# A change to a kernel

A Trainium2 kernel in Tile for eight cores. Each change is traced through the code before it is run; then its result is given, and at the end why.

## The inputs

From the reference program:

~~~python
D_MODEL = 1024
BATCH = 1
SEQ = 1024
DEPTH = 2
GRID_W = 64
CTX_LEN = 256
W_CONV = D_MODEL
W_LRU = D_MODEL
W_EVEN = W_CONV + W_LRU
N_LRU_HEADS = 8
LRU_HEAD_DIM = W_LRU // N_LRU_HEADS
CONV_WIDTH = 31
CONV_PAD = (15, 15)
SHORT_CONV_WIDTH = 4
SHORT_CONV_PAD = (2, 1)
LRU_C = 8.0
W_POOL = 2 * D_MODEL
POOL_WINDOWS = (2, 4, 8, 16)
N_POOL_GROUPS = len(POOL_WINDOWS)
POOL_GROUP_DIM = W_POOL // N_POOL_GROUPS
N_EVEN = (DEPTH + 1) // 2
N_ODD = DEPTH // 2
RMS_EPS = 1e-6
LN_EPS = 1e-5
kernel_name = "hybrid_conv_rglru_pool_prefix_dit"
_drawn_inputs = setup_float32
def setup_float32(seed: int = 0) -> dict:
    key = jax.random.key(0)
    ks = jax.random.split(key, 32)
    f32 = jnp.float32
    def nrm(k, shape, s):
        return s * jax.random.normal(k, shape, f32)
    ua = jax.random.uniform(ks[20], (N_EVEN, 2, W_LRU), f32, 0.9, 0.999)
    pa = ua ** (1.0 / LRU_C)
    lam = jnp.log(pa) - jnp.log1p(-pa)
    return {
        "x": nrm(ks[0], (BATCH, SEQ, D_MODEL), 1.0),
        "c": nrm(ks[1], (BATCH, D_MODEL), 1.0),
        "ctx": nrm(ks[2], (BATCH, CTX_LEN, D_MODEL), 1.0),
        "c_ctx": nrm(ks[3], (D_MODEL,), 1.0),
        "norm_g": 1.0 + nrm(ks[4], (DEPTH, D_MODEL), 0.1),
        "mod_w": nrm(ks[5], (DEPTH, D_MODEL, 3 * D_MODEL), 0.5 * D_MODEL ** -0.5),
        "mod_b": nrm(ks[6], (DEPTH, 3 * D_MODEL), 0.02),
        "ev_w_in": nrm(ks[7], (N_EVEN, D_MODEL, 3 * W_CONV + 2 * W_LRU), D_MODEL ** -0.5),
        "ev_conv_w": nrm(ks[8], (N_EVEN, CONV_WIDTH, W_CONV), CONV_WIDTH ** -0.5),
        "ev_conv_b": nrm(ks[9], (N_EVEN, W_CONV), 0.02),
        "ev_ln_g": 1.0 + nrm(ks[10], (N_EVEN, W_CONV), 0.1),
        "ev_ln_b": nrm(ks[11], (N_EVEN, W_CONV), 0.02),
        "ev_sconv_w": nrm(ks[12], (N_EVEN, SHORT_CONV_WIDTH, W_LRU), SHORT_CONV_WIDTH ** -0.5),
        "ev_sconv_b": nrm(ks[13], (N_EVEN, W_LRU), 0.02),
        "ev_w_r": nrm(ks[14], (N_EVEN, 2, N_LRU_HEADS, LRU_HEAD_DIM, LRU_HEAD_DIM), LRU_HEAD_DIM ** -0.5),
        "ev_b_r": nrm(ks[15], (N_EVEN, 2, W_LRU), 0.02),
        "ev_w_i": nrm(ks[16], (N_EVEN, 2, N_LRU_HEADS, LRU_HEAD_DIM, LRU_HEAD_DIM), LRU_HEAD_DIM ** -0.5),
        "ev_b_i": nrm(ks[17], (N_EVEN, 2, W_LRU), 0.02),
        "ev_lam": lam,
        "ev_w_out": nrm(ks[18], (N_EVEN, W_EVEN, D_MODEL), W_EVEN ** -0.5),
        "od_w_in": nrm(ks[21], (N_ODD, D_MODEL, 2 * W_POOL), D_MODEL ** -0.5),
        "od_w_grp": nrm(ks[22], (N_ODD, N_POOL_GROUPS, POOL_GROUP_DIM, POOL_GROUP_DIM), POOL_GROUP_DIM ** -0.5),
        "od_scale": 1.0 + nrm(ks[23], (N_ODD, W_POOL), 0.1),
        "od_w_out": nrm(ks[24], (N_ODD, W_POOL, D_MODEL), W_POOL ** -0.5),
        "final_g": 1.0 + nrm(ks[25], (D_MODEL,), 0.1),
    }
def setup_float32(seed=0):
    import zlib
    import numpy as np
    out = dict(_drawn_inputs(seed))
    spreads = {}
    factors = {'ctx': 9.584,
     'ev_conv_b': 8.0,
     'ev_ln_g': 6.256,
     'ev_ln_b': 32.485,
     'ev_b_r': 51.438,
     'ev_b_i': 25.016,
     'od_scale': 3.492}
    for name, (base, spread) in spreads.items():
        noise = np.random.default_rng([zlib.crc32(name.encode()), seed]).standard_normal(out[name].shape)
        drawn = base * np.exp(spread * noise) if base else spread * noise
        out[name] = __import__('jax').numpy.asarray(drawn.astype(out[name].dtype))
    for name, factor in factors.items():
        out[name] = (out[name] * factor).astype(out[name].dtype)
    return out
def setup_inputs():
    return {k: jnp.asarray(v).astype(jnp.bfloat16) for k, v in setup_float32(0).items()}
~~~

## The kernel

This version passes the check below. Lines that stand in the diff are not repeated here, as marked.

~~~python
import numpy as np
import ml_dtypes
from concourse import mybir
import concourse.bass as bass
from concourse.libnrt import PhysicalAddress, logical_to_physical_core_id
from concourse.kernels.custom_comms.operand import get_peer_info
BF = mybir.dt.bfloat16
F = mybir.dt.float32
AF = mybir.ActivationFunctionType
OP = mybir.AluOpType
ALL = ("core_a", "core_b", "hbm")
GROUPS = [list(range(8))]
def input_shard_spec():
    return {
        "x": (None, ALL, None),
        "ctx": (None, ALL, None),
        "mod_w": (None, None, ALL),
        "mod_b": (None, ALL),
        "ev_conv_w": (None, None, ALL),
        "ev_conv_b": (None, ALL),
        "ev_sconv_w": (None, None, ALL),
        "ev_sconv_b": (None, ALL),
        "ev_w_r": (None, None, ALL, None, None),
        "ev_w_i": (None, None, ALL, None, None),
        "ev_b_r": (None, None, ALL),
        "ev_b_i": (None, None, ALL),
        "ev_lam": (None, None, ALL),
    }
def _constants():
    ident = np.zeros((128, 144), np.float32)
    ident[np.arange(128), 8 + np.arange(128)] = 1.0
    mask = np.zeros((128, 32), np.float32)
    mask[np.arange(128), np.arange(128) % 32] = 1.0
    early = np.concatenate([ident, mask], axis=1)
    pools = []
    for w in (2, 4, 8, 16):
        m = np.zeros((128, 128), np.float32)
        for t in range(128):
            r, s = divmod(t, 64)
            lo, hi = max(s - w // 2, 0), min(s + w // 2, 64)
            m[r * 64 + lo:r * 64 + hi, t] += 1.0 / (hi - lo)
            m[t, t] -= 1.0
        pools.append(m)
    late = np.concatenate(pools, axis=1)
    return early.astype(ml_dtypes.bfloat16), late.astype(ml_dtypes.bfloat16)
def kernel(tc, ins, outs):
    engines = {mybir.EngineType.PE, mybir.EngineType.Activation, mybir.EngineType.DVE,
               mybir.EngineType.Pool, mybir.EngineType.SP}
    with tc.manual_schedule(engines=engines):
        _emit(tc, ins, outs)
def _emit(tc, ins, outs):
    nc = tc.nc
    V, S, P, T, Q = nc.vector, nc.scalar, nc.gpsimd, nc.tensor, nc.sync
    out = outs[0]
    ins = {k: v[tuple(slice(None) for _ in v.shape)] for k, v in ins.items()}
    early_np, late_np = _constants()
    early_d = nc.inline_tensor(early_np, name="c_early")
    late_d = nc.inline_tensor(late_np, name="c_late")
    sb = tc.sbuf_pool(name="sb", bufs=1)
    pool = sb.__enter__()
    se = tc.sbuf_pool(name="se", bufs=1)
    cur = [se.__enter__()]
    def keep(shape, dt, name, tag=None):
        return pool.tile(shape, dt, name=name, tag=tag or name)
    def tile(shape, dt, name, tag=None):
        return cur[0].tile(shape, dt, name=name, tag=tag or name)
    DEP = mybir.DependencyInfo(mybir.DependencyClass.Sync, mybir.DependencyReason.DATA)
    def after(inst, marker):
        tc.add_manual_dep(inst.ins, marker.ins.name, DEP, reason="DMA queue order")
        return inst
    modv = [keep([128, 8, 6], F, "modv%d" % l) for l in range(2)]
    hT = tile([128, 8, 8, 128], BF, "hT")
    hcT = tile([128, 8, 256], BF, "hcT")
    ucT = keep([128, 8, 128], BF, "ucT")
    ybT = keep([128, 8, 128], BF, "ybT")
    sgaT = keep([128, 8, 128], BF, "sgaT")
    coll = tc.collective(replica_groups=GROUPS, sems=10,
                         shared_outs=[t[:] for t in (modv[0], modv[1], hT, hcT, ucT, ybT, sgaT)])
    cc = coll.__enter__()
    sems = list(cc.sems)
    def gather(dst, src, pat):
        sem = sems.pop(0)
        inc = cc.remote_dma_broadcast_einops(dst, src, remote_sem=sem, repeat=pat)
        cc.wait_inc(sem, inc, acquire=[dst])
    def alltoall(dst, src, pat):
        sem = sems.pop(0)
        inc = cc.remote_dma_broadcast_einops(dst, src, remote_sem=sem, rearrange=pat)
        cc.wait_inc(sem, inc, acquire=[dst])
    psum = tc.psum_pool(name="ps", bufs=1)
    pp = psum.__enter__()
    def bank2(name, dt=F):
        return pp.tile([128, 1024 if dt == F else 2048], dt, name=name, tag="A", bufs=2)
    def bank1(name, dt=F):
        return pp.tile([128, 512 if dt == F else 1024], dt, name=name, tag="B", bufs=4)
    rows_e = keep([16, 128], BF, "rows_e")
    rows_f = keep([22, 128], BF, "rows_f")
    cst = keep([128, 176], BF, "cst")
    ident = cst[:, 8:136]
# ... lines 99 to 111 stand in the diff
    P.dma_start(out=cwr[:], in_=ins["ev_conv_w"][0])
    rows_l = keep([12, 128], BF, "rows_l")
    P.dma_start(out=rows_l[0:1, :], in_=ins["ev_conv_b"])
    P.dma_start(out=rows_l[1:5, :], in_=ins["ev_sconv_w"][0])
    P.dma_start(out=rows_l[5:6, :], in_=ins["ev_sconv_b"])
    P.dma_start(out=rows_l[6:8, :], in_=ins["ev_b_r"][0])
    P.dma_start(out=rows_l[8:10, :], in_=ins["ev_b_i"][0])
    P.dma_start(out=rows_l[10:12, :], in_=ins["ev_lam"][0])
    pid = nc.sync.partition_id()
    VA, VG, GA, XB, GB = range(5)
    win = tile([128, 5, 8, 128], BF, "win")
    def load_win(b):
        return Q.dma_start(
            out=win[:, b],
            in_=ins["ev_w_in"][0][:, bass.ds(pid * 128 + b * 1024, 128)].rearrange("(k p) c -> p k c", p=128))
    load_win(XB)
    Q.dma_start(out=ct[:], in_=ins["ctx"][0])
    eps_t = keep([128, 2], F, "eps_t")
    V.memset(eps_t[:, 0:1], 1e-6)
    V.memset(eps_t[:, 1:2], 1e-5)
    ones = keep([128, 128], BF, "ones")
    V.memset(ones[:], 1.0 / 1024)
    one1 = keep([128, 128], BF, "one1")
    V.memset(one1[:], 1.0)
    xbp = tile([128, 1028], BF, "xbp")
    xcp = tile([128, 260], BF, "xcp")
    V.memset(xbp[:, 0:2], 0.0)
    V.memset(xbp[:, 1026:1028], 0.0)
    V.memset(xcp[:, 0:2], 0.0)
    V.memset(xcp[:, 258:260], 0.0)
    Xg = tile([128, 4, 264], BF, "Xg")
    V.memset(Xg[:, :, 0:4], 0.0)
    V.memset(Xg[:, :, 260:264], 0.0)
    pe_ = bank1("ps_rows_e", BF)
    T.transpose(pe_[:, 0:16], rows_e[:], ident[0:16, 0:16])
    scv = tile([128, 8, 2], BF, "scv")
    S.activation(scv[:].rearrange("p k v -> p v k"), pe_[:, 0:16].rearrange("p (v k) -> p v k", v=2), AF.Silu)
    pf_ = bank1("ps_rows_f", BF)
    T.transpose(pf_[:, 0:22], rows_f[:], ident[0:22, 0:22])
    ve = keep([128, 22], F, "ve")
    V.tensor_copy(ve[:], pf_[:, 0:22])
    g_n = ve[:, 0:16].rearrange("p (l k) -> p l k", l=2)
    mb = ve[:, 16:22].rearrange("p (l j) -> p l j", l=2)
    def mod_mine(l, mw):
        ps = bank1("ps_mod%d" % l)
        for j in range(3):
            for k in range(8):
                T.matmul(ps[:, 2 * j:2 * j + 2], lhsT=mw[:, k, j * 128:(j + 1) * 128], rhs=scv[:, k, :],
                         start=(k == 0), stop=(k == 7))
        mine = keep([128, 6], F, "modm%d" % l)
        mk = V.tensor_tensor(out=mine[:].rearrange("p (j v) -> p j v", v=2),
                             in0=ps[:, 0:6].rearrange("p (j v) -> p j v", v=2),
                             in1=mb[:, l].unsqueeze(2).broadcast_to([128, 3, 2]), op=OP.add)
        gather(modv[l][:], mine[:], "R p f -> S p R f")
        return mk
    def mod_all(l):
        mv = modv[l][:].rearrange("p r (j v) -> p (r j) v", v=2)
        sc = keep([128, 8, 2], F, "mods%d" % l)
# ... lines 170 to 180 stand in the diff
    rx = rstd_of(ssx[:], 1024, 0, "rx")
    xn = tile([128, 1024], BF, "xn", "t1")
# ... lines 183 to 205 stand in the diff
            mk = S.activation(o, i_, AF.Identity, scale=sc0[:, k, 0:1], bias=mv0[:, k, 0:1])
            gather(hT[:, k - 1:k + 1], hmine[:, k - 1:k + 1], "R p k f -> S p k R f")
# ... lines 208 to 236 stand in the diff
    pmat = keep([128, 4, 128], BF, "pmat")
    Q.dma_start(out=pmat[:].rearrange("p a b -> p (a b)"), in_=late_d[:, :])
    odu = keep([128, 4, 8, 512], BF, "odu")
    for g in range(4):
        for h in range(2):
# ... lines 242 to 247 stand in the diff
    for g in range(4):
        for i in range(4):
            T.matmul(wps[32 * i:32 * i + 32, g * 34:(g + 1) * 34], lhsT=cwr[:, 32 * g:32 * g + 32],
                     rhs=cst[0:31, 8 + i - 3:8 + i - 3 + 34], start=True, stop=True, tile_position=(0, 32 * i))
    vl = keep([128, 12], F, "vl")
# ... lines 253 to 283 stand in the diff
        for g in range(2):
            c0 = 32 * (2 * b + g)
            for i in range(4):
                T.matmul(pss[b][32 * i:32 * i + 32, g * 256:(g + 1) * 256].rearrange("p (r n) -> p r n", r=8),
                         lhsT=win[:, blk, k, c0:c0 + 32], rhs=hT[:, k, :, 32 * i:32 * i + 32],
                         start=(k == 0 and g == 0), stop=(k == 7), tile_position=(0, 32 * i), skip_group_check=True)
    for kp in range(4):
        for k in (2 * kp, 2 * kp + 1):
# ... lines 292 to 301 stand in the diff
        if h == 0:
# ... lines 303 to 309 stand in the diff
    for h in range(2):
        for k in range(4):
            T.matmul(ps_u[:, h * 512:(h + 1) * 512], lhsT=sdiag[:, k], rhs=xbp[:, k + 512 * h:k + 512 * h + 512],
                     start=(k == 0), stop=(k == 3))
# ... lines 314 to 321 stand in the diff
    m_ = [tile([128, 1280], F, "m%d" % d) for d in range(2)]
    rt = [tile([128, 1280], BF, "rt%d" % d) for d in range(2)]
    def gate_x(d, wi):
        px = bank2("ps_g%d%d" % (d, wi))
        for h in range(2):
            T.matmul(px[:, h * 512:(h + 1) * 512], lhsT=wri[:, wi, d],
                     rhs=u[:, 256 + h * 512:256 + (h + 1) * 512], start=True, stop=True)
        S.activation((tr, ti)[wi][d][:, 256:1280], px[:], AF.Tanh, scale=0.5,
                     bias=bhalf[:, 2 * wi + d:2 * wi + d + 1])
    def gate_c(wi):
        pc = bank1("ps_gc%d" % wi)
        for d in range(2):
            T.matmul(pc[:, d * 256:d * 256 + 256], lhsT=wri[:, wi, d], rhs=u[:, 0:256], start=True, stop=True)
        for d in range(2):
# ... lines 336 to 354 stand in the diff
    for k in range(4):
        T.matmul(ps_uc[:, 0:256], lhsT=sdiag[:, k], rhs=xcp[:, k:k + 256], start=(k == 0), stop=(k == 3))
# ... lines 357 to 387 stand in the diff
            s = 15 + 4 * q - j + 3
            for g in range(4):
# ... lines 390 to 503 stand in the diff
    sl_ = tc.sbuf_pool(name="sl", bufs=1, reuse_waits="tile")
    cur[0] = sl_.__enter__()
    odg = tile([128, 4, 8, 512], BF, "odg")
    wgrp = tile([128, 4, 4, 512], BF, "wgrp")
    odout = tile([128, 16, 1024], BF, "odout")
    def load_out(q):
        stream(odout[:, 2 * q:2 * q + 2], ins["od_w_out"][0, q * 256:(q + 1) * 256, :])
    for g in range(4):
        for h in range(2):
            stream(odg[:, g, 4 * h:4 * h + 4], ins["od_w_in"][0, 512 * h:512 * h + 512, 2048 + g * 512:2048 + (g + 1) * 512])
        stream(wgrp[:, g], ins["od_w_grp"][0, g])
        if g >= 1:
            load_out(2 * g - 2)
            load_out(2 * g - 1)
    load_out(6)
    load_out(7)
    psum2 = tc.psum_pool(name="ps2", bufs=1, reuse_waits="tile")
    pq = psum2.__enter__()
# ... lines 522 to 536 stand in the diff
        V.tensor_copy(us[g][:], ps[:])
    def st_pool(g):
        ps = bk("ps_d%d" % g)
        for c in range(4):
            T.matmul(ps[:, c * 128:(c + 1) * 128], lhsT=us[g][:, c * 128:(c + 1) * 128], rhs=pmat[:, g],
                     start=True, stop=True)
        dts[g] = tile([128, 4, 128], BF, "dt%d" % g)
        V.tensor_copy(dts[g][:].rearrange("p a b -> p (a b)"), ps[:])
    def st_g(g):
        ps = zin(1, g)
        sgs[g] = tile([128, 512], BF, "sg%d" % g)
        S.activation(sgs[g][:], ps[:], AF.Silu)
    def st_grp(g):
        ps = bk("ps_y%d" % g)
        for k in range(4):
# ... lines 552 to 567 stand in the diff
                T.matmul(ps_f[:, h * 512:(h + 1) * 512], lhsT=yts[g][:, c], rhs=odout[:, 4 * g + c, h * 512:(h + 1) * 512],
                         start=(g == 0 and c == 0), stop=(g == 3 and c == 3), skip_group_check=True)
# ... lines 570 to 598 stand in the diff
    def lanes(src, dst):
        peer = get_peer_info(src, dst)
# ... lines 601 to 607 stand in the diff
            others = [(q, *lanes(core_of(arm, q), arm.pa)) for q in range(1, 8)]
            close = [o for o in others if o[0] < 4]
# ... lines 610 to 625 stand in the diff
    coll2.__exit__(None, None, None)
    psum2.__exit__(None, None, None)
    sl_.__exit__(None, None, None)
    sb.__exit__(None, None, None)
~~~

## The check

Each version is built for the chip and then run in the instruction-level simulator with its race detector on. The run must end, and the outputs must be finite and agree with the reference within bounds. A version can fail by a data race, a semaphore race, a deadlock, NaN or inf, wrong values, a read of memory that it has not written, or a refusal by the build. The simulator fills memory that was never written with NaN and refuses most reads of bytes that still belong to an earlier tile. Tile gives a tile its slot at its first write; tiles of one tag take their slots in the order in which the code first writes them, while other ready work may be reordered; a deadlock over slots is found when the kernel is built.

## Change 1, to the kernel above

~~~diff
--- before.py
+++ after.py
@@ -99,13 +99,15 @@
     xt = keep([128, 1024], BF, "xt")
     mw0 = tile([128, 8, 384], BF, "mw0", "mw")
     ct = tile([32, 1024], BF, "ct")
+    def load_mw0(eng, h):
+        eng.dma_start(out=mw0[:, 4 * h:4 * h + 4],
+                      in_=ins["mod_w"][0, 512 * h:512 * h + 512].rearrange("(k p) c -> p k c", p=128))
     Q.dma_start(out=rows_e[0:8, :], in_=ins["c"].rearrange("o (k p) -> (o k) p", p=128))
-    S.dma_start(out=xt[:], in_=ins["x"][0])
+    load_mw0(S, 0)
     Q.dma_start(out=rows_e[8:16, :], in_=ins["c_ctx"].rearrange("(k p) -> k p", p=128))
     S.dma_start(out=cst[:], in_=early_d[:, :])
-    for h in range(2):
-        Q.dma_start(out=mw0[:, 4 * h:4 * h + 4],
-                    in_=ins["mod_w"][0, 512 * h:512 * h + 512].rearrange("(k p) c -> p k c", p=128))
+    load_mw0(Q, 1)
+    S.dma_start(out=xt[:], in_=ins["x"][0])
     Q.dma_start(out=rows_f[0:16, :], in_=ins["norm_g"].rearrange("l (k p) -> (l k) p", p=128))
     Q.dma_start(out=rows_f[16:22, :], in_=ins["mod_b"].rearrange("l (k p) -> (l k) p", p=128))
     cwr = tile([31, 128], BF, "cwr")
@@ -170,11 +172,14 @@
         V.scalar_tensor_tensor(out=sc[:], in0=mv[:, 8:16], scalar=1.0,
                                in1=g_n[:, l].unsqueeze(2).broadcast_to([128, 8, 2]), op0=OP.add, op1=OP.mult)
         return mv, sc
+    warm = keep([128, 1], F, "warm")
+    def preload(func):
+        S.activation(warm[:], eps_t[:, 0:1], func)
     def rstd_of(ssq, n, eps, name, parts=128):
         r = keep([128, 1], F, name)
-        S.activation(r[0:parts], ssq, AF.Sqrt, scale=1.0 / n, bias=eps_t[0:parts, eps:eps + 1])
-        V.reciprocal(r[0:parts], r[0:parts])
+        S.activation(r[0:parts], ssq, AF.Abs_reciprocal_sqrt, scale=1.0 / n, bias=eps_t[0:parts, eps:eps + 1])
         return r
+    preload(AF.Abs_reciprocal_sqrt)
     junk = keep([128, 1024], BF, "junk")
     ssx = tile([128, 1], F, "ssx")
     S.activation(junk[:], xt[:], AF.Square, accum_out=ssx[:])
@@ -183,23 +188,26 @@
     V.tensor_scalar(out=xn[:], in0=xt[:], scalar1=rx[:], scalar2=None, op0=OP.mult)
     mk = mod_mine(0, mw0)
     after(load_win(VG), mk)
-    xps = bank1("xps", BF)
-    for k in range(8):
-        T.transpose(xps[:, k * 128:(k + 1) * 128], xn[:, k * 128:(k + 1) * 128], ident)
+    xps = [bank1("xps%d" % b, BF) for b in range(2)]
+    for k in range(8):
+        T.transpose(xps[k % 2][:, (k // 2) * 128:(k // 2 + 1) * 128], xn[:, k * 128:(k + 1) * 128], ident)
     junk2 = tile([32, 1024], BF, "junk2", "t0")
     ssc = tile([32, 1], F, "ssc")
     S.activation(junk2[:], ct[:], AF.Square, accum_out=ssc[:])
     rc = rstd_of(ssc[:], 1024, 0, "rc", 32)
     cn = tile([32, 1024], BF, "cn", "t2")
     V.tensor_scalar(out=cn[:], in0=ct[:], scalar1=rc[0:32], scalar2=None, op0=OP.mult)
-    cps = bank1("cps", BF)
-    for k in range(8):
-        T.transpose(cps[:, k * 32:(k + 1) * 32], cn[:, k * 128:(k + 1) * 128], ident[0:32, 0:32])
+    cps = [bank1("cps%d" % b, BF) for b in range(2)]
+    for k in range(8):
+        T.transpose(cps[k % 2][:, (k // 2) * 32:(k // 2 + 1) * 32], cn[:, k * 128:(k + 1) * 128], ident[0:32, 0:32])
+    ps_w = bank2("ps_w")
+    for j in range(8):
+        T.matmul(ps_w[:, 0:512], lhsT=ident, rhs=xt[:, 0:512], start=True, stop=True)
     mv0, sc0 = mod_all(0)
     hmine = tile([128, 8, 128], BF, "hmine", "t3")
     for k in range(8):
         o = hmine[:, k].rearrange("p (i n) -> p i n", i=4)
-        i_ = xps[:, k * 128:(k + 1) * 128].rearrange("p (n i) -> p i n", i=4)
+        i_ = xps[k % 2][:, (k // 2) * 128:(k // 2 + 1) * 128].rearrange("p (n i) -> p i n", i=4)
         if k % 2 == 0:
             V.tensor_scalar(out=o, in0=i_, scalar1=sc0[:, k, 0:1], scalar2=mv0[:, k, 0:1], op0=OP.mult, op1=OP.add)
         else:
@@ -208,29 +216,33 @@
     after(load_win(VA), mk)
     cmine = tile([128, 8, 32], BF, "cmine")
     for k in range(8):
-        i_ = cps[:, k * 32:(k + 1) * 32]
+        i_ = cps[k % 2][:, (k // 2) * 32:(k // 2 + 1) * 32]
         if k % 2 == 0:
             V.tensor_scalar(out=cmine[:, k], in0=i_, scalar1=sc0[:, k, 1:2], scalar2=mv0[:, k, 1:2], op0=OP.mult, op1=OP.add)
         else:
-            S.activation(cmine[:, k], i_, AF.Identity, scale=sc0[:, k, 1:2], bias=mv0[:, k, 1:2])
+            mk = S.activation(cmine[:, k], i_, AF.Identity, scale=sc0[:, k, 1:2], bias=mv0[:, k, 1:2])
     gather(hcT[:].rearrange("p k (r f) -> p k r f", r=8), cmine[:], "R p k f -> S p k R f")
     wri = tile([128, 2, 2, 128], BF, "wri")
     Q.dma_start(out=wri[:, 0], in_=ins["ev_w_r"][0, :, 0].rearrange("k i j -> i k j"))
     Q.dma_start(out=wri[:, 1], in_=ins["ev_w_i"][0, :, 0].rearrange("k i j -> i k j"))
-    load_win(GB)
-    load_win(GA)
+    after(load_win(GB), mk)
     mw1 = tile([128, 8, 384], BF, "mw1", "mw")
     Q.dma_start(out=mw1[:], in_=ins["mod_w"][1].rearrange("(k p) c -> p k c", p=128))
+    load_win(GA)
     rows_m = keep([32, 128], BF, "rows_m")
     Q.dma_start(out=rows_m[0:8, :], in_=ins["ev_ln_g"].rearrange("o (k p) -> (o k) p", p=128))
     Q.dma_start(out=rows_m[8:16, :], in_=ins["ev_ln_b"].rearrange("o (k p) -> (o k) p", p=128))
     Q.dma_start(out=rows_m[16:32, :], in_=ins["od_scale"].rearrange("o (k p) -> (o k) p", p=128))
     flow = []
     def stream(dst, src):
-        d = Q.dma_start(out=dst, in_=src.rearrange("(k p) c -> p k c", p=128))
-        if len(flow) >= 2:
-            after(d, flow[-2])
-        flow.append(d)
+        rows = src.shape[0] // 2
+        for j in range(2):
+            n = rows // 128
+            d = Q.dma_start(out=dst[:, n * j:n * j + n],
+                            in_=src[rows * j:rows * j + rows].rearrange("(k p) c -> p k c", p=128))
+            if len(flow) >= 4:
+                after(d, flow[-4])
+            flow.append(d)
     wout = keep([128, 16, 1024], BF, "wout")
     for q in range(8):
         stream(wout[:, 2 * q:2 * q + 2], ins["ev_w_out"][0, q * 256:(q + 1) * 256, :])
@@ -242,6 +254,17 @@
             stream(odu[:, g, 4 * h:4 * h + 4], ins["od_w_in"][0, 512 * h:512 * h + 512, g * 512:(g + 1) * 512])
     fgb = keep([128, 1024], BF, "fgb")
     Q.dma_start(out=fgb[:], in_=ins["final_g"].unsqueeze(0).broadcast_to([128, 1024]))
+    def gate_diag(mv, name, eng):
+        gb_ = keep([128, 8], BF, "gb" + name)
+        eng.tensor_copy(gb_[:], mv[:, 16:24, 0])
+        dg = keep([128, 8, 128], BF, "dg" + name, "dg")
+        eng.tensor_tensor(out=dg[:], in0=ident.unsqueeze(1).broadcast_to([128, 8, 128]),
+                          in1=gb_[:].unsqueeze(2).broadcast_to([128, 8, 128]), op=OP.mult)
+        return dg
+    def gate_mm(ps, dg):
+        for k in range(8):
+            T.matmul(ps[:, k * 128:(k + 1) * 128], lhsT=one1[:], rhs=dg[:, k], start=True, stop=True)
+    dg0 = gate_diag(mv0, "0", V)
     pl_ = bank1("ps_rows_l", BF)
     T.transpose(pl_[:, 0:12], rows_l[:], ident[0:12, 0:12])
     wps = bank1("wps")
@@ -253,31 +276,29 @@
     V.tensor_copy(vl[:], pl_[:, 0:12])
     conv_b = vl[:, 0:1]
     sconv_b = vl[:, 5:6]
+    kc = tile([128, 2], F, "kc")
+    S.activation(kc[:], vl[:, 10:12], AF.Softplus, scale=-1.0)
+    preload(AF.Exp)
     sdiag = tile([128, 4, 128], BF, "sdiag")
     for k in range(4):
         V.tensor_scalar(out=sdiag[:, k], in0=ident, scalar1=vl[:, 1 + k:2 + k], scalar2=None, op0=OP.mult)
-    kc = tile([128, 2], F, "kc")
-    S.activation(kc[:], vl[:, 10:12], AF.Softplus, scale=-1.0)
     khalf = tile([128, 2], F, "khalf")
     V.tensor_scalar(out=khalf[:], in0=kc[:], scalar1=-4.0, scalar2=None, op0=OP.mult)
     khalfn = tile([128, 2], F, "khalfn")
     V.tensor_scalar(out=khalfn[:], in0=kc[:], scalar1=4.0, scalar2=None, op0=OP.mult)
     bhalf = tile([128, 4], F, "bhalf")
     V.tensor_scalar(out=bhalf[:], in0=vl[:, 6:10], scalar1=0.5, scalar2=None, op0=OP.mult)
-    warm = keep([128, 1], F, "warm")
-    S.activation(warm[:], kc[:, 0:1], AF.Tanh)
     wsh = tile([128, 4, 34], BF, "wsh")
     V.tensor_scalar(out=wsh[:].rearrange("p a b -> p (a b)"), in0=wps[:, 0:136], scalar1=0.5, scalar2=None, op0=OP.mult)
     cB = tile([128, 4, 34, 32], BF, "cB")
-    def build_cB(g):
+    for g in range(4):
         V.tensor_tensor(out=cB[:, g], in0=cst[:, 144:176].unsqueeze(1).broadcast_to([128, 34, 32]),
                         in1=wsh[:, g].unsqueeze(2).broadcast_to([128, 34, 32]), op=OP.mult)
-    build_cB(0)
-    build_cB(1)
-    build_cB(2)
     def hrows(k, h):
         return hT[:, k, 4 * h:4 * h + 4].rearrange("p r f -> p (r f)")
     ps_xb = bank2("ps_xb")
+    ps_g0 = bank2("ps_g0")
+    gr0 = keep([128, 1024], BF, "gr0")
     pvg = [bank1("ps_vg%d" % b) for b in range(2)]
     pva = [bank1("ps_va%d" % b) for b in range(2)]
     def gated(pss, blk, k, b):
@@ -292,10 +313,10 @@
             for h in range(2):
                 T.matmul(ps_xb[:, h * 512:(h + 1) * 512], lhsT=win[:, XB, k], rhs=hrows(k, h),
                          start=(k == 0), stop=(k == 7))
-        if kp < 3:
-            for k in (2 * kp, 2 * kp + 1):
-                for b in range(2):
-                    gated(pvg, VG, k, b)
+        if kp == 0:
+            gate_mm(ps_g0, dg0)
+            for h in range(2):
+                S.copy(gr0[:, 512 * h:512 * h + 512], ps_g0[:, 512 * h:512 * h + 512])
     for h in range(2):
         o = xbp[:, 2 + 512 * h:2 + 512 * (h + 1)].rearrange("p (r n i) -> p r i n", r=4, i=4)
         i_ = ps_xb[:, 512 * h:512 * (h + 1)].rearrange("p (r i n) -> p r i n", r=4, i=4)
@@ -303,7 +324,7 @@
             V.tensor_copy(o, i_)
         else:
             S.copy(o, i_)
-    for k in (6, 7):
+    for k in range(4):
         for b in range(2):
             gated(pvg, VG, k, b)
     ps_u = bank2("ps_u")
@@ -314,8 +335,9 @@
     u = tile([128, 1280], BF, "u")
     V.tensor_scalar(out=u[:, 256:768], in0=ps_u[:, 0:512], scalar1=sconv_b, scalar2=None, op0=OP.add)
     S.activation(u[:, 768:1280], ps_u[:, 512:1024], AF.Identity, bias=sconv_b)
-    for k in range(8):
-        gated(pva, VA, k, 0)
+    for k in range(4, 8):
+        for b in range(2):
+            gated(pvg, VG, k, b)
     tr = [tile([128, 1280], F, "tr%d" % d) for d in range(2)]
     ti = [tile([128, 1280], BF, "ti%d" % d) for d in range(2)]
     a_ = [tile([128, 1280], F, "a%d" % d) for d in range(2)]
@@ -336,19 +358,23 @@
             S.activation((tr, ti)[wi][d][:, 0:256], pc[:, d * 256:d * 256 + 256], AF.Tanh, scale=0.5,
                          bias=bhalf[:, 2 * wi + d:2 * wi + d + 1])
     sg = tile([128, 1024], BF, "sg", "t6")
-    def conf_gate(b):
-        sl = slice(512 * b, 512 * b + 512)
-        S.activation(sg[:, sl], pvg[b][:], AF.Tanh, scale=0.5)
-        V.scalar_tensor_tensor(out=Xg[:, 2 * b:2 * b + 2, 4:260], in0=sg[:, sl].rearrange("p (g n) -> p g n", g=2),
+    def conf_tanh(b):
+        S.activation(sg[:, 512 * b:512 * b + 512], pvg[b][:], AF.Tanh, scale=0.5)
+    def conf_mul(b):
+        V.scalar_tensor_tensor(out=Xg[:, 2 * b:2 * b + 2, 4:260],
+                               in0=sg[:, 512 * b:512 * b + 512].rearrange("p (g n) -> p g n", g=2),
                                scalar=1.0, in1=pva[b][:].rearrange("p (g n) -> p g n", g=2), op0=OP.add, op1=OP.mult)
     gate_x(0, 0)
     gate_x(1, 0)
-    conf_gate(0)
+    conf_tanh(0)
+    conf_tanh(1)
+    for k in range(8):
+        gated(pva, VA, k, 0)
+    conf_mul(0)
     ps_xc = bank1("ps_xc")
     for k in range(8):
         T.matmul(ps_xc[:, 0:256], lhsT=win[:, XB, k], rhs=hcT[:, k], start=(k == 0), stop=(k == 7))
     V.tensor_copy(xcp[:, 2:258], ps_xc[:, 0:256])
-    build_cB(3)
     gate_x(0, 1)
     gate_x(1, 1)
     ps_uc = bank1("ps_uc")
@@ -357,31 +383,31 @@
     V.tensor_scalar(out=u[:, 0:256], in0=ps_uc[:, 0:256], scalar1=sconv_b, scalar2=None, op0=OP.add)
     for k in range(8):
         gated(pva, VA, k, 1)
-    conf_gate(1)
+    conf_mul(1)
     gate_c(0)
     gate_c(1)
-    for d in range(2):
-        S.activation(a_[d][:], tr[d][:], AF.Exp, scale=khalf[:, d:d + 1], bias=khalf[:, d:d + 1])
-        P.tensor_tensor(out=m_[d][:], in0=a_[d][:], in1=a_[d][:], op=OP.mult)
-        S.activation(tr[d][:], tr[d][:], AF.Tanh, scale=khalfn[:, d:d + 1], bias=khalfn[:, d:d + 1])
-        V.scalar_tensor_tensor(out=ti[d][:], in0=ti[d][:], scalar=1.0, in1=u[:], op0=OP.add, op1=OP.mult)
-    for d in range(2):
-        V.scalar_tensor_tensor(out=m_[d][:], in0=m_[d][:], scalar=1.0, in1=tr[d][:], op0=OP.add, op1=OP.mult)
-        S.activation(rt[d][:], m_[d][:], AF.Sqrt, scale=0.25)
-    def zblock(blk, name):
-        ps = bank2("ps_" + name)
+    mod_mine(1, mw1)
+    def zhalf(ps, blk, h):
         for k in range(8):
-            for h in range(2):
-                T.matmul(ps[:, h * 512:(h + 1) * 512], lhsT=win[:, blk, k], rhs=hrows(k, h),
-                         start=(k == 0), stop=(k == 7))
-        return ps
+            T.matmul(ps[:, h * 512:(h + 1) * 512], lhsT=win[:, blk, k], rhs=hrows(k, h),
+                     start=(k == 0), stop=(k == 7))
     def zsilu(ps, name, tag):
         o = tile([128, 1024], BF, name, tag)
         for h in range(2):
             S.activation(o[:, 512 * h:512 * h + 512].rearrange("p (r n i) -> p r i n", r=4, i=4),
                          ps[:, 512 * h:512 * h + 512].rearrange("p (r i n) -> p r i n", r=4, i=4), AF.Silu)
         return o
+    for d in range(2):
+        S.activation(a_[d][:], tr[d][:], AF.Exp, scale=khalf[:, d:d + 1], bias=khalf[:, d:d + 1])
+        P.tensor_tensor(out=m_[d][:], in0=a_[d][:], in1=a_[d][:], op=OP.mult)
+        S.activation(tr[d][:], tr[d][:], AF.Tanh, scale=khalfn[:, d:d + 1], bias=khalfn[:, d:d + 1])
+        V.scalar_tensor_tensor(out=ti[d][:], in0=ti[d][:], scalar=1.0, in1=u[:], op0=OP.add, op1=OP.mult)
+    def lru_sqrt(d):
+        V.scalar_tensor_tensor(out=m_[d][:], in0=m_[d][:], scalar=1.0, in1=tr[d][:], op0=OP.add, op1=OP.mult)
+        S.activation(rt[d][:], m_[d][:], AF.Sqrt, scale=0.25)
+    ps_gb = bank2("ps_gb")
     ps_cv = bank2("ps_cv")
+    zhalf(ps_gb, GB, 0)
     for j in range(4):
         qs = [q for q in range(-6, 7) if -3 <= 15 + 4 * q - j <= 30]
         for q in qs:
@@ -390,114 +416,107 @@
                 T.matmul(ps_cv[32 * g:32 * g + 32, j * 256:(j + 1) * 256], lhsT=cB[:, g, s],
                          rhs=Xg[:, g, 4 + q:4 + q + 256], start=(q == qs[0]), stop=(q == qs[-1]),
                          tile_position=(0, 32 * g))
-    mod_mine(1, mw1)
-    ps_gb = zblock(GB, "sgb")
+    zhalf(ps_gb, GB, 1)
+    lru_sqrt(0)
     uc = tile([128, 1024], BF, "uc", "t1")
-    S.activation(uc[:].rearrange("p (n j) -> p j n", j=4), ps_cv[:].rearrange("p (j n) -> p j n", j=4),
-                 AF.Identity, bias=conv_b)
+    V.tensor_scalar(out=uc[:].rearrange("p (n j) -> p j n", j=4), in0=ps_cv[:].rearrange("p (j n) -> p j n", j=4),
+                    scalar1=conv_b, scalar2=None, op0=OP.add)
     alltoall(ucT[:], uc[:].rearrange("p (s f) -> p s f", s=8), "R p S f -> S p R f")
-    sgb = zsilu(ps_gb, "sgb", "t2")
-    ps_ga = zblock(GA, "sga")
+    lru_sqrt(1)
+    mv1, sc1 = mod_all(1)
+    ps_ga = bank2("ps_ga")
+    for h in range(2):
+        zhalf(ps_ga, GA, h)
     pm_ = bank1("ps_rows_m", BF)
     T.transpose(pm_[:, 0:32], rows_m[:], ident[0:32, 0:32])
+    V.tensor_tensor(out=rt[0][:], in0=rt[0][:], in1=ti[0][:], op=OP.mult)
+    hs = [tile([128, 1280], BF, "hd%d" % d, "tr%d" % d) for d in range(2)]
+    V.tensor_tensor_scan(out=hs[0][:], data0=a_[0][:], data1=rt[0][:], initial=0.0, op0=OP.mult, op1=OP.add)
+    vm = keep([128, 32], F, "vm")
+    V.tensor_copy(vm[:], pm_[:, 0:32])
+    usq = tile([128, 8, 128], BF, "usq", "ti0")
+    P.tensor_tensor(out=usq[:], in0=ucT[:], in1=ucT[:], op=OP.mult)
+    ps_st = bank1("ps_st")
+    for k in range(8):
+        T.matmul(ps_st[:, 0:128], lhsT=ones[:], rhs=ucT[:, k], start=(k == 0), stop=(k == 7))
+    for k in range(8):
+        T.matmul(ps_st[:, 128:256], lhsT=ones[:], rhs=usq[:, k], start=(k == 0), stop=(k == 7))
+    mean = tile([128, 128], F, "mean")
+    V.tensor_copy(mean[:], ps_st[:, 0:128])
+    mnb = tile([128, 128], BF, "mnb")
+    V.tensor_copy(mnb[:], ps_st[:, 0:128])
+    var = tile([128, 128], F, "var")
+    V.tensor_tensor(out=var[:], in0=mean[:], in1=mean[:], op=OP.mult)
+    V.tensor_tensor(out=var[:], in0=ps_st[:, 128:256], in1=var[:], op=OP.subtract)
+    V.tensor_scalar(out=var[:], in0=var[:], scalar1=0.0, scalar2=None, op0=OP.max)
+    rsb = tile([128, 128], BF, "rsb")
+    preload(AF.Abs_reciprocal_sqrt)
+    S.activation(rsb[:], var[:], AF.Abs_reciprocal_sqrt, bias=eps_t[:, 1:2])
+    preload(AF.Silu)
+    un = tile([128, 8, 128], BF, "un", "m0")
+    V.tensor_tensor(out=un[:], in0=ucT[:], in1=mnb[:].unsqueeze(1).broadcast_to([128, 8, 128]), op=OP.subtract)
+    yaT = tile([128, 8, 128], BF, "yaT")
+    for h in range(2):
+        ks = slice(4 * h, 4 * h + 4)
+        V.tensor_tensor(out=un[:, ks], in0=un[:, ks], in1=rsb[:].unsqueeze(1).broadcast_to([128, 4, 128]), op=OP.mult)
     sga = zsilu(ps_ga, "sga", "t3")
     alltoall(sgaT[:], sga[:].rearrange("p (s f) -> p s f", s=8), "R p S f -> S p R f")
-    hs = []
-    for d in range(2):
-        a, bx = a_[d], rt[d]
-        V.tensor_tensor(out=bx[:], in0=rt[d][:], in1=ti[d][:], op=OP.mult)
-        hd = tile([128, 1280], BF, "hd%d" % d, "tr%d" % d)
-        if d == 0:
-            V.tensor_tensor_scan(out=hd[:], data0=a[:], data1=bx[:], initial=0.0, op0=OP.mult, op1=OP.add)
-        else:
-            hc = tile([128, 256], F, "hc")
-            V.tensor_tensor_scan(out=hc[:, ::-1], data0=a[:, 255::-1], data1=bx[:, 255::-1], initial=0.0,
-                                 op0=OP.mult, op1=OP.add)
-            V.tensor_tensor_scan(out=hd[:, 1279:255:-1], data0=a[:, 1279:255:-1], data1=bx[:, 1279:255:-1],
-                                 initial=hc[:, 0:1], op0=OP.mult, op1=OP.add)
-        hs.append(hd)
+    for k in range(8):
+        S.activation(yaT[:, k], un[:, k], AF.Silu, scale=vm[:, k:k + 1], bias=vm[:, 8 + k:9 + k])
+    sgb = zsilu(ps_gb, "sgb", "t2")
+    bx1 = rt[1]
+    V.tensor_tensor(out=bx1[:], in0=rt[1][:], in1=ti[1][:], op=OP.mult)
+    hc = tile([128, 256], F, "hc")
+    V.tensor_tensor_scan(out=hc[:, ::-1], data0=a_[1][:, 255::-1], data1=bx1[:, 255::-1], initial=0.0,
+                         op0=OP.mult, op1=OP.add)
+    V.tensor_tensor_scan(out=hs[1][:, 1279:255:-1], data0=a_[1][:, 1279:255:-1], data1=bx1[:, 1279:255:-1],
+                         initial=hc[:, 0:1], op0=OP.mult, op1=OP.add)
     yb = tile([128, 1024], BF, "yb", "t0")
     V.tensor_tensor(out=yb[:], in0=hs[0][:, 256:1280], in1=hs[1][:, 256:1280], op=OP.add)
     V.tensor_tensor(out=yb[:], in0=yb[:], in1=sgb[:], op=OP.mult)
     alltoall(ybT[:], yb[:].rearrange("p (s f) -> p s f", s=8), "R p S f -> S p R f")
-    usq = tile([128, 8, 128], BF, "usq", "ti0")
-    V.tensor_tensor(out=usq[:], in0=ucT[:], in1=ucT[:], op=OP.mult)
-    ps_st = bank1("ps_st")
-    for k in range(8):
-        T.matmul(ps_st[:, 0:128], lhsT=ones[:], rhs=ucT[:, k], start=(k == 0), stop=(k == 7))
-    for k in range(8):
-        T.matmul(ps_st[:, 128:256], lhsT=ones[:], rhs=usq[:, k], start=(k == 0), stop=(k == 7))
-    st = tile([128, 256], F, "st")
-    V.tensor_copy(st[:], ps_st[:, 0:256])
-    var = tile([128, 128], F, "var")
-    V.tensor_tensor(out=var[:], in0=st[:, 0:128], in1=st[:, 0:128], op=OP.mult)
-    V.tensor_tensor(out=var[:], in0=st[:, 128:256], in1=var[:], op=OP.subtract)
-    V.tensor_scalar(out=var[:], in0=var[:], scalar1=0.0, scalar2=None, op0=OP.max)
-    S.activation(var[:], var[:], AF.Sqrt, bias=eps_t[:, 1:2])
-    un = tile([128, 8, 128], BF, "un", "ti1")
-    V.tensor_tensor(out=un[:], in0=ucT[:], in1=st[:, 0:128].unsqueeze(1).broadcast_to([128, 8, 128]), op=OP.subtract)
-    V.reciprocal(var[:], var[:])
-    rsb = tile([128, 128], BF, "rsb")
-    V.tensor_copy(rsb[:], var[:])
-    vm = keep([128, 32], F, "vm")
-    V.tensor_copy(vm[:], pm_[:, 0:32])
-    yaT = tile([128, 8, 128], BF, "yaT")
-    for h in range(2):
-        ks = slice(4 * h, 4 * h + 4)
-        V.tensor_tensor(out=un[:, ks], in0=un[:, ks], in1=rsb[:].unsqueeze(1).broadcast_to([128, 4, 128]), op=OP.mult)
-        for k in range(4 * h, 4 * h + 4):
-            V.tensor_scalar(out=un[:, k], in0=un[:, k], scalar1=vm[:, k:k + 1], scalar2=vm[:, 8 + k:9 + k],
-                            op0=OP.mult, op1=OP.add)
-        S.activation(yaT[:, ks], un[:, ks], AF.Silu)
     for h in range(2):
         ks = slice(4 * h, 4 * h + 4)
         V.tensor_tensor(out=yaT[:, ks], in0=yaT[:, ks], in1=sgaT[:, ks], op=OP.mult)
-    def gate_rows(mv, name):
-        dg = tile([128, 8, 128], BF, "dg" + name, "dg")
+    ps_o = bank2("ps_o")
+    def oproj(h, src, k0, first):
         for k in range(8):
-            V.tensor_scalar(out=dg[:, k], in0=ident, scalar1=mv[:, 16 + k, 0:1], scalar2=None, op0=OP.mult)
-        g = keep([128, 1024], BF, "gr" + name)
-        for h in range(2):
-            ps = bank1("ps_gr%s%d" % (name, h))
-            for k in range(4):
-                T.matmul(ps[:, k * 128:(k + 1) * 128], lhsT=one1[:], rhs=dg[:, 4 * h + k], start=True, stop=True)
-            V.tensor_copy(g[:, 512 * h:512 * h + 512], ps[:])
-        return g
-    ps_o = bank2("ps_o")
-    for h in range(2):
-        for k in range(8):
-            T.matmul(ps_o[:, h * 512:(h + 1) * 512], lhsT=ybT[:, k], rhs=wout[:, 8 + k, h * 512:(h + 1) * 512],
-                     start=(k == 0), stop=False)
-    mv1, sc1 = mod_all(1)
-    gr0 = gate_rows(mv0, "0")
-    gr1 = gate_rows(mv1, "1")
-    for h in range(2):
-        for k in range(8):
-            T.matmul(ps_o[:, h * 512:(h + 1) * 512], lhsT=yaT[:, k], rhs=wout[:, k, h * 512:(h + 1) * 512],
-                     start=False, stop=(k == 7))
+            T.matmul(ps_o[:, h * 512:(h + 1) * 512], lhsT=src[:, k], rhs=wout[:, k0 + k, h * 512:(h + 1) * 512],
+                     start=(first and k == 0), stop=(not first and k == 7))
+    for h in range(2):
+        oproj(h, yaT, 0, True)
+    for h in range(2):
+        oproj(h, ybT, 8, False)
+    preload(AF.Abs_reciprocal_sqrt)
     x1 = keep([128, 1024], F, "x1")
+    x1b = tile([128, 1024], BF, "x1b", "t2")
+    xd = tile([128, 1024], BF, "xd", "t6")
     ss1 = keep([128, 2], F, "ss1")
-    def residual(ps, gr, base, dst, ss):
-        for h in range(2):
-            sl = slice(h * 512, (h + 1) * 512)
-            V.tensor_tensor(out=dst[:, sl], in0=ps[:, sl], in1=gr[:, sl], op=OP.mult)
-            V.tensor_tensor(out=dst[:, sl], in0=dst[:, sl], in1=base[:, sl], op=OP.add)
-            S.activation(junk[:, sl], dst[:, sl], AF.Square, accum_out=ss[:, h:h + 1])
-        V.tensor_tensor(out=ss[:, 0:1], in0=ss[:, 0:1], in1=ss[:, 1:2], op=OP.add)
-    residual(ps_o, gr0, xt, x1, ss1)
+    for h in range(2):
+        sl = slice(h * 512, (h + 1) * 512)
+        V.tensor_tensor(out=xd[:, sl], in0=ps_o[:, sl], in1=gr0[:, sl], op=OP.mult)
+        V.tensor_tensor(out=x1b[:, sl], in0=xd[:, sl], in1=xt[:, sl], op=OP.add)
+        S.activation(junk[:, sl], x1b[:, sl], AF.Square, accum_out=ss1[:, h:h + 1])
+    V.tensor_tensor(out=ss1[:, 0:1], in0=ss1[:, 0:1], in1=ss1[:, 1:2], op=OP.add)
     r1 = rstd_of(ss1[:, 0:1], 1024, 0, "r1")
-    x1n = keep([128, 1024], BF, "x1n")
-    V.tensor_scalar(out=x1n[:], in0=x1[:], scalar1=r1[:], scalar2=None, op0=OP.mult)
+    dgr = keep([128, 128], BF, "dgr")
+    V.tensor_scalar(out=dgr[:], in0=ident, scalar1=r1[:], scalar2=None, op0=OP.mult)
     h1T = keep([128, 8, 128], BF, "h1T")
-    ps_h = bank1("ps_h", BF)
-    for k in range(8):
-        T.transpose(ps_h[:, k * 128:(k + 1) * 128], x1n[:, k * 128:(k + 1) * 128], ident)
-        if k % 2 == 0:
-            V.tensor_scalar(out=h1T[:, k], in0=ps_h[:, k * 128:(k + 1) * 128], scalar1=sc1[:, k, 0:1],
-                            scalar2=mv1[:, k, 0:1], op0=OP.mult, op1=OP.add)
+    ps_h = [bank1("ps_h%d" % b) for b in range(2)]
+    ko = (0, 4, 1, 5, 2, 6, 3, 7)
+    for k in ko:
+        T.matmul(ps_h[k // 4][:, (k % 4) * 128:(k % 4 + 1) * 128], lhsT=x1b[:, k * 128:(k + 1) * 128], rhs=dgr[:],
+                 start=True, stop=True)
+    for k in ko:
+        i_ = ps_h[k // 4][:, (k % 4) * 128:(k % 4 + 1) * 128]
+        if k < 4:
+            V.tensor_scalar(out=h1T[:, k], in0=i_, scalar1=sc1[:, k, 0:1], scalar2=mv1[:, k, 0:1],
+                            op0=OP.mult, op1=OP.add)
         else:
-            S.activation(h1T[:, k], ps_h[:, k * 128:(k + 1) * 128], AF.Identity, scale=sc1[:, k, 0:1],
-                         bias=mv1[:, k, 0:1])
+            S.activation(h1T[:, k], i_, AF.Identity, scale=sc1[:, k, 0:1], bias=mv1[:, k, 0:1])
+    preload(AF.Silu)
+    P.tensor_tensor(out=x1[:], in0=xd[:], in1=xt[:], op=OP.add)
+    dg1 = gate_diag(mv1, "1", P)
     coll.__exit__(None, None, None)
     psum.__exit__(None, None, None)
     se.__exit__(None, None, None)
@@ -522,15 +541,15 @@
     def bk(name, dt=F):
         return pq.tile([128, 512 if dt == F else 1024], dt, name=name, tag="C", bufs=6)
     fin = keep([128, 8, 1024], BF, "fin", "wout")
-    coll2 = tc.collective(replica_groups=GROUPS, shared_outs=[fin[:]], sems=3)
+    coll2 = tc.collective(replica_groups=GROUPS, shared_outs=[fin[:]], sems=4)
     cf = coll2.__enter__()
     ps_f = pq.tile([128, 1024], F, name="ps_f", tag="O", bufs=1)
     def zin(h, g):
         ps = bk("ps_z%d%d" % (h, g))
-        for k in range(8):
-            T.matmul(ps[:], lhsT=h1T[:, k], rhs=(odu, odg)[h][:, g, k], start=(k == 0), stop=(k == 7))
+        for n, k in enumerate(ko):
+            T.matmul(ps[:], lhsT=h1T[:, k], rhs=(odu, odg)[h][:, g, k], start=(n == 0), stop=(n == 7))
         return ps
-    us, dts, sgs, yts = {}, {}, {}, {}
+    us, dts, sgs, yts, ys = {}, {}, {}, {}, {}
     def st_u(g):
         ps = zin(0, g)
         us[g] = tile([128, 512], BF, "ug%d" % g)
@@ -552,16 +571,14 @@
             T.matmul(ps[:], lhsT=dts[g][:, k], rhs=wgrp[:, g, k], start=(k == 0), stop=(k == 3))
         y = tile([128, 512], BF, "y%d" % g)
         V.tensor_tensor(out=y[:], in0=ps[:], in1=sgs[g][:], op=OP.mult)
+        ys[g] = y
+    def st_tr(g):
         pt = bk("ps_yt%d" % g, BF)
         for c in range(4):
-            T.transpose(pt[:, c * 128:(c + 1) * 128], y[:, c * 128:(c + 1) * 128], ident)
+            T.transpose(pt[:, c * 128:(c + 1) * 128], ys[g][:, c * 128:(c + 1) * 128], ident)
         yts[g] = tile([128, 4, 128], BF, "yt%d" % g)
-        for c in range(4):
-            sc_ = vm[:, 16 + 4 * g + c:17 + 4 * g + c]
-            if c % 2 == 0:
-                V.tensor_scalar(out=yts[g][:, c], in0=pt[:, c * 128:(c + 1) * 128], scalar1=sc_, scalar2=None, op0=OP.mult)
-            else:
-                S.activation(yts[g][:, c], pt[:, c * 128:(c + 1) * 128], AF.Copy, scale=sc_)
+        V.tensor_tensor(out=yts[g][:], in0=pt[:, 0:512].rearrange("p (c t) -> p c t", c=4),
+                        in1=vm[:, 16 + 4 * g:20 + 4 * g].unsqueeze(2).broadcast_to([128, 4, 128]), op=OP.mult)
     def st_out(g):
         for h in range(2):
             for c in range(4):
@@ -570,29 +587,48 @@
     st_u(0)
     st_u(1)
     st_pool(0)
-    st_g(0)
     st_u(2)
     st_pool(1)
-    st_grp(0)
-    st_g(1)
     st_u(3)
     st_pool(2)
+    st_g(0)
+    st_pool(3)
+    st_grp(0)
+    gr1 = keep([128, 1024], BF, "gr1")
+    for h in range(2):
+        ps = bk("ps_gr1%d" % h)
+        for k in range(4):
+            T.matmul(ps[:, k * 128:(k + 1) * 128], lhsT=one1[:], rhs=dg1[:, 4 * h + k], start=True, stop=True)
+        S.copy(gr1[:, 512 * h:512 * h + 512], ps[:])
+    st_g(1)
+    st_tr(0)
     st_grp(1)
     st_out(0)
     st_g(2)
-    st_pool(3)
+    st_tr(1)
     st_grp(2)
     st_out(1)
     st_g(3)
+    st_tr(2)
     st_grp(3)
     st_out(2)
+    st_tr(3)
     st_out(3)
+    preload(AF.Abs_reciprocal_sqrt)
     x2 = tile([128, 1024], F, "x2")
+    xg = tile([128, 1024], F, "xg")
     ss2 = tile([128, 2], F, "ss2")
-    residual(ps_f, gr1, x1, x2, ss2)
+    for h in range(2):
+        sl = slice(h * 512, (h + 1) * 512)
+        V.tensor_tensor(out=x2[:, sl], in0=ps_f[:, sl], in1=gr1[:, sl], op=OP.mult)
+        V.tensor_tensor(out=x2[:, sl], in0=x2[:, sl], in1=x1[:, sl], op=OP.add)
+        S.activation(junk[:, sl], x2[:, sl], AF.Square, accum_out=ss2[:, h:h + 1])
+        V.tensor_tensor(out=xg[:, sl], in0=x2[:, sl], in1=fgb[:, sl], op=OP.mult)
+    V.tensor_tensor(out=ss2[:, 0:1], in0=ss2[:, 0:1], in1=ss2[:, 1:2], op=OP.add)
     r2 = rstd_of(ss2[:, 0:1], 1024, 0, "r2")
     ot = tile([128, 1024], BF, "ot")
-    V.scalar_tensor_tensor(out=ot[:], in0=x2[:], scalar=r2[:], in1=fgb[:], op0=OP.mult, op1=OP.mult)
+    S.activation(ot[:, 0:512], xg[:, 0:512], AF.Copy, scale=r2[:])
+    V.tensor_scalar(out=ot[:, 512:1024], in0=xg[:, 512:1024], scalar1=r2[:], scalar2=None, op0=OP.mult)
     def core_of(arm, r):
         return PhysicalAddress.from_phys(
             logical_to_physical_core_id(arm.logical - arm.logical % 8 + r, arm.node_id_4), node_id=arm.node_id_4)
@@ -601,7 +637,7 @@
         return peer, bin(peer.peer_dma_mask).count("1")
     def store(q, t, c0, c1):
         nc.sync.dma_start(out=out[0, q * 128:(q + 1) * 128, c0:c1], in_=t)
-    near, far0, far1 = cf.sems
+    sib, near, far0, far1 = cf.sems
     for arm in tc.SwitchCoreId([mybir.EngineType.Pool, mybir.EngineType.SP]):
         r = arm.logical % 8
         if r == 0:
@@ -610,16 +646,17 @@
             cross = [o for o in others if o[0] >= 4]
             store(0, ot[:], 0, 1024)
             cf.wait_entry_barrier(synchronizes=[fin[:]])
-            cf.wait_inc(near, sum(o[2] for o in close), acquire=[fin[:, 0:4]])
-            for o in close:
-                store(o[0], fin[:, o[0]], 0, 1024)
+            for qs, sem in (((1,), sib), ((2, 3), near)):
+                cf.wait_inc(sem, sum(o[2] for o in close if o[0] in qs), acquire=[fin[:, qs[0]:qs[-1] + 1]])
+                for q in qs:
+                    store(q, fin[:, q], 0, 1024)
             for h, sem in enumerate((far0, far1)):
                 cf.wait_inc(sem, sum(o[2] for o in cross), acquire=[fin[:, 4:8, 512 * h:512 * h + 512]])
                 for o in cross:
                     store(o[0], fin[:, o[0], 512 * h:512 * h + 512], 512 * h, 512 * h + 512)
         else:
             peer, _ = lanes(arm.pa, core_of(arm, 0))
-            parts = [(near, 0, 1024)] if r < 4 else [(far0, 0, 512), (far1, 512, 1024)]
+            parts = [(sib if r == 1 else near, 0, 1024)] if r < 4 else [(far0, 0, 512), (far1, 512, 1024)]
             for sem, c0, c1 in parts:
                 cf.remote_dma(fin[:, r, c0:c1], ot[:, c0:c1], remote_sem=sem, pid=peer.peer_pid,
                               routing_id=peer.peer_routing_id, dma_engine_mask=peer.peer_dma_mask)
~~~

### Trace

1. Hunks in order.
 - mw0 half 0 and xt swap places on the S queue.
 - `rstd_of` becomes one `Abs_reciprocal_sqrt`; `warm` moves up and `preload` is new.
 - xps and cps become two tag B tiles each; `ps_w` (tag A) is new.
 - cmine reassigns `mk`; the GB, mw1, GA loads reorder; `stream` halves its DMAs.
 - `gate_diag`/`gate_mm` build dg0 and gr0 early, with `ps_g0` in tag A.
 - VG and VA matmuls move; `conf_gate` splits; `mod_mine(1)` moves up.
 - `ps_gb`, `ps_cv`, `ps_ga` reorder; layer norm, scans and output projection are rewritten (tags ti0, m0, tr0/1, t2, t6).
 - h1T comes from diagonal matmuls; x1 and dg1 are on P.
 - Tail stages reorder over tag C, gr1 is built there, `xg` is new, and coll2 has four semaphores.

2. Loads. `load_mw0` h=0 covers rows 0:512 and k 0:4; h=1 covers 512:1024 and k 4:8. All of mw0 is written. `preload` reads `eps_t[:, 0:1]`, set by the V memset above it.

3. Is the new activation legal? Its operands are SBUF, with scale 1/n and a [parts,1] bias, output fp32 (rsb bf16). The argument is a nonnegative sum plus eps, and var is clamped at 0, so no infinity arises. The Trainium skill warns of accuracy for `Rsqrt` and `Reciprocal`; it does not say anything of `Abs_reciprocal_sqrt`. Some risk stays here.

4. Tag B, four slots: pe_, pf_, ps_mod0, xps0 fill them. xps1 takes pe_'s (read by scv), cps0 pf_'s (read by ve), cps1 ps_mod0's (read by `mine`). pl_ waits for hmine or cmine reads, which need only modv0's gather and no later matmul. Then wps, pvg0, pvg1 follow. pva0 can use pl_'s slot (vl copied), ps_xc wps's (wsh done), ps_uc pvg0's (`conf_tanh(0)` is already issued), pva1 pvg1's. gc0, gc1, ps_mod1, pm_, ps_st, ps_h0, ps_h1 each follow tiles whose readers stand earlier in code. No cycle.

5. Tag A, two slots of two banks: ps_w, ps_xb; ps_g0 takes ps_w's slot, since only matmuls touch ps_w. ps_u needs gr0's S.copy or the xbp copies, both earlier in code. Four px tiles follow, each read by a Tanh. Then `zhalf(ps_gb, GB, 0)`, ps_cv, ps_gb half 1, ps_ga.

6. Does ps_ga lock up? ps_gb is read only by `sgb = zsilu(ps_gb...)`, which S issues after `sga = zsilu(ps_ga...)`. If ps_ga had to take ps_gb's slot, PE and S would wait on each other. But slots come from a free pool, and ps_cv is released by V's `uc`, which stands before ps_ga's first matmul. `uc` needs the convolution and nothing of ps_ga. So ps_ga takes ps_cv's slot. ps_o then takes the slot sga frees. This closes on the free pool rather than a rotation.

7. VG groups: `start=(k == 0 and g == 0)`. The loop k 0..3 then 4..7 covers each k once for both b, stop at 7. In each bank and quadrant, g=0 clears the bits and g=1's first matmul overwrites, as the Trainium skill's PSUM page allows for one `first_mm` with disjoint columns. The order inside `gated` is untouched.

8. gr0: out[t,c] = sum_p 1·dg[p,c], which is gb[c] on all rows. Chunks k 0..3 sit in bank 0, 4..7 in bank 1; nothing accumulates. mv0 index 16+k is the gate third. dg0 is complete before its read; dg1 shares tag "dg" and follows the early `gate_mm`.

9. `conf_mul(0)` on V needs pva0, whose matmuls precede; xcp's copy follows on V, before PE's ps_uc. `conf_mul(1)` follows pva1. Each wait points backwards.

10. Reused tags: usq (ti0) follows `rt[0]*ti[0]`; un (m0) follows the Sqrt that reads m_[0]; hd0/hd1 follow lru_sqrt reading tr. hs[1] is written in 256:1280 only, and yb reads only 256:1280. x1b (t2) follows yb's read of sgb; xd (t6) follows conf_mul's read of sg. No unwritten byte is read.

11. Layer norm: var reads ps_st and SBUF var, one PSUM input. P's usq has SBUF operands only, as GpSimd requires. Silu with scale ln_g and bias ln_b equals the former affine plus Silu. vm is copied before S uses it. V issues un before bx1; S issues rsb, sga, yaT, sgb, none waiting on a later V instruction.

12. ps_o: yaT starts at k=0 for each h, ybT stops at k=7; halves are separate banks, so neither start clears the other. dgr is diagonal r1, hence ps_h[c,t] = x1b[t,c]·r1[t], four blocks of 128 fp32 per bank. V reads k<4, S k≥4: separate banks. x1 = xd + xt on P is all SBUF; x1 is kept past the se exit.

13. Collective semaphores: two mod, four hT, one hcT, ucT, sgaT, ybT make 10, as allotted. Every core pops in the same order. mod_mine(1) waiting sooner on peers depends on mw1, scv and mb, so cores cannot hold each other.

14. `stream`: 256 rows give n=1, halves 0:1 and 1:2; 512 rows give n=2. Whole destinations are covered, and flow[-4] was issued before.

15. Tail: tag C has six banks plus ps_f's two, eight in all. Order z00, z01, d0, z02, d1, z03, d2, z10, d3, y0, two gr1, z11, yt0, y1, and so on; each is drained by a V or S instruction issued at once. st_tr(g) follows ys[g], st_out(g) follows yts[g] (3 included). The zin start and stop go by n in `ko`, so all eight k are summed. yts multiplies PSUM bf16 by an SBUF broadcast, legal.

16. Space. sb is about 94,432 bytes (wout and odu 65,536; the rest about 28,900). sl_: 81,920 weights, 20 tiles of 1,024, x2 and xg 8,192, ot 2,048, ss2 32: 112,672. Sum 207,104 against about 212,800. The se pool, roughly 114,000, sums to about 208,400; it loses dg and st (3,072) and gains mean and mnb (768), so it shrinks more than sb grows. Both fit.

17. Stores: core 1 increments `sib`, cores 2 and 3 `near`, cores 4–7 far0/far1. Core 0 waits sib for q=1's lanes and near for q in (2,3), acquiring fin[1:2] and fin[2:4]. Counts match senders, one meaning per semaphore. ot's halves come from S and V; each send reads bytes already written in code order.

18. Weighing: no fault survives. The riskiest new access is ps_ga's first write, closed by `uc` reading ps_cv before it under free-pool allocation. Remaining doubts are that allocation and the new activation's accuracy. The forecast is a pass.

Verdict before the run: it passes the check (chance of passing: 80 in 100).

### Result

The version passed the check.

## Why change 1 passed

A near version deadlocked:

~~~text
concourse.bass_interp.DeadlockException: Deadlock detected!
Tile un_985 (needed by I-986, InstTensorTensor from kernel.py::457) is waiting for a slot of tag 'ti1' of pool 'se' (bufs=1); all of that tag's slots are held by ti1_546.
If the tiles on a line above must be live at the same time, raise bufs= for their tag or give some of them another tag.
Core 0, ins I-988, InstTensorTensor from kernel.py::461 deadlocked waiting for instruction I-986, InstTensorTensor from kernel.py::457 to complete in instruction I-988
Core 0, ins I-989, InstTensorTensor from kernel.py::461 deadlocked waiting for instruction I-986, InstTensorTensor from kernel.py::457 to complete in instruction I-989
[cut]
~~~

From that version to this one:

~~~diff
--- before.py
+++ after.py
@@ -454,5 +454,5 @@
     S.activation(rsb[:], var[:], AF.Abs_reciprocal_sqrt, bias=eps_t[:, 1:2])
     preload(AF.Silu)
-    un = tile([128, 8, 128], BF, "un", "ti1")
+    un = tile([128, 8, 128], BF, "un", "m0")
     V.tensor_tensor(out=un[:], in0=ucT[:], in1=mnb[:].unsqueeze(1).broadcast_to([128, 8, 128]), op=OP.subtract)
     yaT = tile([128, 8, 128], BF, "yaT")
~~~

The place most easily broken is the slot that `un` borrows. The change moves the second direction's product, `V.tensor_tensor(out=bx1[:], in0=rt[1][:], in1=ti[1][:], op=OP.mult)`, below the layer norm, while before the change it stood above `un`. So `ti[1]` is still to be read when `un` is first written.

Every tag of the pool `se` has one slot (`bufs=1`), and `un`'s write has to wait until the old tile's last reader is done. In the near version `un` had tag "ti1". Its write, the subtract I-986, waited for ti1_546, whose remaining reader is the `bx1` multiply, issued later on V. Under the manual schedule V keeps code order, so the reader could not pass the blocked writer. The two multiplies by `rsb`, I-988 and I-989, from kernel.py::461, four lines below the subtract, are listed as waiting for I-986.

The passing line is `un = tile([128, 8, 128], BF, "un", "m0")`. The last reader of `m_[0]` is the `AF.Sqrt` activation in `lru_sqrt(0)`, issued before `un` and dependent on nothing after it. `usq` may keep "ti0", because `rt[0]*ti[0]` stands above it. In the kernel before the change both `bx` products preceded `un`, which is what protected "ti1" there.

On a chip. No chip run of this version is shown, and a pass in the simulator leaves that open.

The trace in hindsight. The forecast was right. Step 10 decided it: "un (m0) follows the Sqrt that reads m_[0]" is the fact the near version lacked, though the trace did not remark that "ti1" had become unusable.

Step 1 is false in "swap places on the S queue": before the change mw0 half 0 was loaded on Q, and it moves to S ahead of cst and xt. Step 4 holds: after pl_, wps, pvg0 and pvg1, tag B is first written in the order pva0, ps_xc, ps_uc, pva1, although `bank1` is called for pva1 together with pva0.

Step 13 is false in "mod_mine(1) waiting sooner on peers": `cc.wait_inc` only announces a count and holds no engine there, and the wait falls on the later reads of `modv[1]` in `mod_all(1)`; that cores do not hold each other still stands. Step 17 holds: `ot` is written above the sends, and Tile's tracking makes each send wait for those writes. The pass settles the doubts left on `ps_ga`'s slot, in the build, and on the new activation's accuracy, in the simulator.

To carry over. When a change moves a tile's last read later on an engine that keeps code order under the manual schedule, check every tile that reuses its one-slot tag: the new tile's first write must not stand before that read on the same engine.
